# A change to a kernel

A Trainium2 kernel in raw Bass. Each change is traced through the code before it is run; then its result is given, and at the end why.

## The inputs

From the reference program:

~~~python
D_MODEL = 1024
BATCH = 1
SEQ = 256
DEPTH = 1
HEAD_DIM = 128
DSA_HEADS = 4
MOBA_HEADS = 4
IDX_HEADS = 8
IDX_DIM = 64
DSA_TOPK_MAX = 256
MOBA_BLOCK = 256
MOBA_TOPK = 3
D_FF = -(-8 * D_MODEL // 768) * 256
ROPE_THETA = 10000.0
EPS = 1e-6
NEG = -1e30
DSA_Q_BLOCK = 128
MOBA_Q_BLOCK = 32
DSA_W = DSA_HEADS * HEAD_DIM
MOBA_W = MOBA_HEADS * HEAD_DIM
IN_SIZES = (DSA_W, DSA_W, DSA_W, IDX_HEADS * IDX_DIM, IDX_DIM, IDX_HEADS,
            MOBA_W, MOBA_W, MOBA_W, D_MODEL, D_MODEL)
IN_W = sum(IN_SIZES)
N_MOD = 6
DEPTH_2 = 2
N_A_LAYERS = DEPTH_2 // 2
N_B_LAYERS = DEPTH_2 - N_A_LAYERS
D_FF_2 = 2816
CONV_WIDTH = 3
N_HEADS = 16
HEAD_DIM_2 = D_MODEL // N_HEADS
N_KV_GROUPS = 4
HEADS_PER_GROUP = N_HEADS // N_KV_GROUPS
CMP_BLOCK = 32
CMP_STRIDE = 16
CMP_HIDDEN = 4 * HEAD_DIM_2
SEL_BLOCK = 64
N_SELECT = 16
WINDOW = 512
N_BRANCH = 3
N_KV_SLOTS = 6
QUERY_CHUNK = 32
FORCE_SCORE = 1e9
MASK_SCORE = -1e30
_drawn_inputs = setup_inputs
def setup_inputs(seed=0):
    out = dict(first_inputs(seed))
    for name, value in second_inputs(seed + 1).items():
        if name != "x":
            out[name + "_2"] = value
    return out
def setup_inputs(seed=0):
    import zlib
    import numpy as np
    out = dict(_drawn_inputs(seed))
    spreads = {}
    factors = {'g_mix_norm': 3.996,
     'g_ffn_norm': 2.802,
     'g_q_dsa': 8.0,
     'g_k_dsa': 8.0,
     'g_q_moba': 8.0,
     'g_k_moba': 8.0,
     'ffn_norm_2': 4.331,
     'kv_norm_2': 8.0,
     'cmp_pos_2': 3.219,
     'cmp_b1_2': 61.434,
     'k_norm_2': 8.0,
     'q_norm_2': 8.0}
    for name, (base, spread) in spreads.items():
        noise = np.random.default_rng([zlib.crc32(name.encode()), seed]).standard_normal(out[name].shape)
        drawn = base * np.exp(spread * noise) if base else spread * noise
        out[name] = __import__('jax').numpy.asarray(drawn.astype(out[name].dtype))
    for name, factor in factors.items():
        out[name] = (out[name] * factor).astype(out[name].dtype)
    return out
~~~

## The kernel

This version passes the check below. Parts that the changes do not touch are left out, as marked.

~~~python
from contextlib import ExitStack
import numpy as np
import concourse.bass as bass
from concourse import mybir
ALU = mybir.AluOpType
# ... lines 6 to 11 stand in the diff
TT = T // P
D = 1024
KT = D // P
FF = 2816
GC = 256
NJ = FF // GC
UNIT = 2048
RING = 3
EARLY = 6
HD = 128
NH = 4
IH, ID = 8, 64
TOPK = 64
NQ, DH, NG = 16, 64, 4
CB, CS = 32, 16
NC = (T - CB) // CS + 1
# ... lines 28 to 31 left out
C_ID, C_ONE, C_COSH, C_SINH = 0, 128, 256, 512
C_COSI, C_SINI, C_MASK, C_CM, C_CV, C_END = 768, 896, 1024, 1280, 1312, 1344
def constant_table():
# ... lines 35 to 41 left out
        for tt in range(TT):
# ... lines 43 to 48 left out
    for tt in range(TT):
        ok = end[None, :] <= (np.arange(P) + tt * P)[:, None]
# ... lines 51 to 56 stand in the diff
        item = dict(a, kind=kind)
        plan.append(item)
        return item
    def lin(stage, chunk, parts, before_evac=()):
# ... lines 61 to 65 left out
    def tgroup(stage, n, **a):
        return [dict(a, kind="tp", stage=stage, g=g) for g in range(n)]
    def ffn(f, stage, norm):
        add("ffn", f=f, stage=stage, norm=norm, unit=len(units))
        for j in range(NJ + 1):
            if j < NJ:
# ... lines 72 to 77 stand in the diff
            add("square")
# ... lines 79 to 82 left out
    def attention(items):
        steps = []
        for i in range(len(items) + 2):
            s = []
            if i < len(items):
                s += [dict(items[i], kind="qk"), dict(items[i], kind="sm")]
            if 1 <= i <= len(items):
                s.append(dict(items[i - 1], kind="tp", stage="p", g=0))
            if i >= 2:
                s.append(dict(items[i - 2], kind="pv"))
            steps.append(s)
        return steps
    def part(stage, chunk, number, parts, after=(), inside=()):
# ... lines 96 to 104 left out
    def evac(stage, chunk=0):
# ... lines 106 to 190 left out
    plan.extend([dict(kind="tp", stage="kvt", g=g, c=2) for g in range(2)])
# ... lines 192 to 200 left out
    plan.append(dict(kind="tp", stage="hc", g=0, c=1))
    add("cmp", s=1)
    plan.append(dict(kind="tp", stage="kc", g=0))
    norm(7, True)
    lin("qg", 0, 2)
# ... lines 206 to 219 stand in the diff
    ffn(4, "f4", 8)
# ... lines 221 to 226 left out
    for item in plan:
# ... lines 228 to 248 left out
    for item in full:
# ... lines 250 to 262 left out
        elif k in ("lin", "evac"):
# ... lines 264 to 282 left out
        if k == "ffn":
            item["tg"], item["hl"], item["gi"] = number("tg", NJ), number("hl", NJ), number("gi", NJ)
            for u in range(item["have"], min(item["unit"] + 3 * NJ + RING, len(units))):
                unit_raw[u] = len(raw)
# ... lines 287 to 293 stand in the diff
    find, made = {}, {}
    for item in full:
        k, st = item["kind"], item.get("stage")
# ... lines 297 to 303 stand in the diff
            find["unit", st, item["chunk"]] = item["unit"]
        if k == "glu":
# ... lines 306 to 311 left out
    freed = [("raw_done", r[1] + 1) if r[0] == "unit" else ("mod_used_" + r[3], r[4] + 1) for r in raw]
# ... lines 313 to 319 stand in the diff
        return w.rearrange("(k p) n -> p k n", p=P)
# ... lines 321 to 327 left out
        stage, c, part = units[u]
        ks = slice(4 * part, 4 * part + 4)
        if stage in in_at:
# ... lines 331 to 334 left out
        if stage in plain:
# ... lines 336 to 351 left out
    with ExitStack() as ctx:
        def sb(name, shape, dt=F32):
            return ctx.enter_context(nc.sbuf_tensor(name, [P, *shape], dt))
        sems = {}
        def sem(name):
            if name not in sems:
                sems[name] = ctx.enter_context(nc.semaphore(name))
            return sems[name]
# ... lines 360 to 362 left out
        h_hi = sb("h_hi", [KT, T], F32R)
        h_lo = sb("h_lo", [KT, T], F32R)
# ... lines 365 to 369 left out
        const = sb("const", [C_END])
# ... lines 371 to 385 left out
        rq = sb("rq", [2, TT, NH])
        rqn = sb("rqn", [TT, NQ])
        mn = sb("mn", [80])
# ... lines 389 to 394 stand in the diff
        def carve(*shape):
            n = int(np.prod(shape))
            v = arena[:, used[0]:used[0] + n]
            used[0] += n
            assert used[0] <= arena_size, (used[0], arena_size)
            if len(shape) == 1:
                return v
            names = "abcd"[:len(shape)]
            return v.rearrange(f"p ({' '.join(names)}) -> p {' '.join(names)}",
                               **{k: s for k, s in zip(names[1:], shape[1:])})
        s_s = carve(2, T)
        p_s = carve(2, T)
        pt_s = carve(2, T)
# ... lines 408 to 411 left out
        q_t, k_t = carve(NH, T), carve(NH, T)
        early_at.append(used[0])
        v_s = carve(TT, 512)
        qi_t = carve(4, T)
        ki_t = carve(T)
        o1 = carve(TT, D)
# ... lines 418 to 436 left out
        used[0] = base
# ... lines 438 to 440 left out
        b_s = carve(TT, D)
# ... lines 442 to 452 stand in the diff
        w2 = carve(2, 2, DH)
        b1r = carve(2, 256)
# ... lines 455 to 471 stand in the diff
        def mask_of(item):
            if item["b"] == "dsa":
                return mask_d[:, item["tt"], 0:P * (item["tt"] + 1)]
            return const[:, C_MASK + P * (1 - item["tt"]):C_MASK + 2 * P]
        def wait_group(eng, tg):
            eng.wait_ge(sem(f"t_free{tg % 2}"), tg // 2 + 1)
# ... lines 478 to 480 left out
        def wait_pair(eng, pi):
            eng.wait_ge(sem(f"pair_free{pi % 2}"), pair_after[pi])
# ... lines 483 to 501 left out
            def wait(self, n=None):
                self.eng.wait_ge(self.sem, self.count if n is None else n)
            def step(self, ins):
                self(ins)
                self.wait()
# ... lines 507 to 517 left out
                eng.wait_ge(sem("t_done"), find["tg", "mod", m - 2] + 1)
# ... lines 519 to 553 left out
            sp.dma_start(const[:, 0:C_COSH], A["const"][:, 0:C_COSH]).then_inc(sem("const_full"), 16)
# ... lines 555 to 659 left out
        def _(act):
# ... lines 661 to 669 left out
            for item in plan:
# ... lines 671 to 677 left out
                    act.dma_start(const[:, C_COSH:], A["const"][:, C_COSH:]).then_inc(sem("tables_full"), 16)
# ... lines 679 to 691 left out
                if k == "tp":
# ... lines 693 to 699 stand in the diff
                        col = {2: 16, 3: 48, 4: 24, 5: 64, 6: 32, 7: 56, 8: 40}[item["norm"]]
                        for kk in range(2):
                            ins = act.activation(h_hi[:, 2 * g + kk, :], b[:, kk * T:(kk + 1) * T], ACT.Copy,
                                                 scale=cols1[:, col + 2 * g + kk:col + 2 * g + kk + 1])
                        ins.then_inc(sem("hi_t"), 1)
                    elif st == "normf":
# ... lines 706 to 708 left out
                        for kk in range(2):
                            c = 2 * g + kk
# ... lines 711 to 717 stand in the diff
                    elif st in ("qb", "kb", "qa", "ka"):
                        dst = (q_t if st[0] == "q" else k_t)[:, 2 * g:2 * g + 2, :].rearrange("p a b -> p (a b)")
                        act.activation(dst, b[:, :], ACT.Copy).then_inc(free, 1)
                    elif st == "qi":
                        act.activation(qi_t[:, 2 * g:2 * g + 2, :].rearrange("p a b -> p (a b)"), b[:, :], ACT.Copy)\
                           .then_inc(free, 1)
                    elif st == "ki":
                        act.activation(ki_t, b[:, 0:T], ACT.Copy).then_inc(free, 1)
# ... lines 726 to 738 left out
                    elif st == "hc":
                        act.wait_ge(sem("zeros_ready"), 1)
                        bv = b[:, 0:120].rearrange("p (k c) -> p k c", k=2)
                        if item["c"] == 0:
                            act.activation(hc_t, bv, ACT.Copy).then_inc(free, 1)
                        else:
                            for kk in range(2):
                                for hh in range(4):
                                    ins = act.activation(hc_p[:, kk, :, hh, 0:NC],
                                                         bv[:, kk, :].rearrange("p (g n) -> p g n", g=NG), ACT.Copy)
                            ins.then_inc(free, 1)
# ... lines 750 to 756 stand in the diff
                if k == "evac":
                    st, c, pi = item["stage"], item["chunk"], item["pi"]
                    b = [bank[2 * (pi % 2) + tt] for tt in range(TT)]
                    free = sem(f"pair_free{pi % 2}")
# ... lines 761 to 817 left out
                            act.wait_ge(sem("t_done"), find["tg", "qn", (0, 1)] + 1)
# ... lines 819 to 829 left out
                if k == "sm":
# ... lines 831 to 834 left out
                        act.wait_ge(sem("t_done"), find["tg", "p", it - 2] + 1)
                    act.activation(p_s[:, it % 2, 0:n], s_s[:, it % 2, 0:n], ACT.Exp, scale=-1.0,
                                   bias=mn[:, it:it + 1], accum_out=sm[:, it:it + 1]).then_inc(sem("exp_done"), 1)
                if k == "sigmoid":
                    act.wait_ge(sem("o_ready"), 2 * NH * TT)
                    act.dma_start(b_row[0:1, :], A["b_mod"][0:1, 5 * D:6 * D]).then_inc(sem("b_row_full"), 16)
                    for c_ in range(2):
                        wait_pair(act, find["pi", "gb", c_])
# ... lines 843 to 845 left out
                    ins.then_inc(sem("sig_ready"), 1)
# ... lines 847 to 857 stand in the diff
                                   ACT.Copy).then_inc(sem("xp_hi_ready"), 1)
                if k == "glu":
                    if item["j"] == 0:
                        act.wait_ge(sem("rstd_ready"), 4)
                    act.wait_ge(sem("unit_used"), item["unit"] + 2)
# ... lines 863 to 865 left out
                    act.wait_ge(sem("t_done"), item["tg"] + 1)
                    act.activation(v_t[:, 2 * item["j"]:2 * item["j"] + 2, 2:2 + T],
                                   bank[6 + item["tg"] % 2][:, :].rearrange("p (a t) -> p a t", a=2), ACT.Copy)\
                       .then_inc(sem(f"t_free{item['tg'] % 2}"), 1)
# ... lines 870 to 896 left out
                            act.wait_ge(sem("t_done"), tg + 1 + two(1))
# ... lines 898 to 915 left out
        def _(dve):
# ... lines 917 to 950 left out
            for item in plan:
# ... lines 952 to 975 left out
                if k == "tp":
# ... lines 977 to 980 left out
                        dve.wait_ge(sem("t_done"), tg + 1)
# ... lines 982 to 1007 left out
                    if st == "cb":
                        c0 = 2 * g
                        dve.wait_ge(sem("t_done"), tg + 1)
# ... lines 1011 to 1014 left out
                        dve.tensor_tensor(h_lo[:, c0:c0 + 2, :].rearrange("p a b -> p (a b)"), yv, hv.bitcast(F32), ALU.subtract)\
                           .then_inc(free, 1)
                    if st == "p" and item["it"] % 2:
# ... lines 1018 to 1023 stand in the diff
                    dve.wait_ge(sem("v_t_ready"), 1)
                    for kt in (2 * item["g"], 2 * item["g"] + 1):
                        cw = [cols1[:, 72 + 8 * w + kt:73 + 8 * w + kt] for w in range(3)]
                        cv = cv_t[:, kt, :]
# ... lines 1028 to 1030 left out
                if k == "evac":
                    st, c, pi = item["stage"], item["chunk"], item["pi"]
# ... lines 1033 to 1073 left out
                        dve.wait_ge(sem("t_done"), find["tg", before, 1] + 1)
# ... lines 1075 to 1108 left out
                            dve.wait_ge(sem("t_done"), find["tg", "kvt", (1, 1)] + 1)
# ... lines 1110 to 1131 left out
                        dve.scalar_tensor_tensor(sc, rl[:, hh, 0:n], wi[:, item["tt"], h:h + 1], prev, ALU.mult, ALU.add)\
# ... lines 1133 to 1146 left out
                if k == "sm":
                    it, tt = item["it"], item["tt"]
                    n = P * (tt + 1)
# ... lines 1150 to 1183 stand in the diff
                        src = bank[4 + e][:, 0:128].rearrange("p (m n) -> p m n", n=16)[:, :, 0:NC]
                        tick(dve.tensor_tensor(pv[:, :, e, 0:NC], src, r_, ALU.mult))
# ... lines 1186 to 1198 stand in the diff
                    tick.step(dve.tensor_tensor(small[:, 32:48], small[:, 32:48], g0, ALU.mult))
# ... lines 1200 to 1251 left out
                    def step(jb, i=None):
                        two = lambda a: 0 if i is None else a * 2 * i
                        def next_lo(q):
                            u = item["unit"] + (2 + 3 * (jb - 1) if jb else 0) + q + RING
                            if u >= len(units) or u < item["have"]:
                                return
                            lo_split(u, unit_raw[u], two)
                        if jb < NJ:
                            next_lo(0)
                            for tt in range(TT):
                                dve.wait_ge(sem("sg_ready"), 2 * (item["gi"] + jb) + tt + 1 + two(2))
                                dve.scalar_tensor_tensor(glu_a[:, tt, :], bank[tt][:, GC:2 * GC], rstd[:, tt:tt + 1] if f else 1.0,
                                                         glu_s[:, tt, :], ALU.mult, ALU.mult).then_inc(sem("act_ready"), 1)
                            if jb < NJ - 1:
                                for q in ([1, 2] if jb else [1]):
                                    next_lo(q)
                            tg = item["tg"] + jb
                            dve.wait_ge(sem("hi_t"), item["hl"] + jb + 1 + two(1))
                            dve.tensor_tensor(f_lo[:, jb % 2, :, :].rearrange("p a b -> p (a b)"), bank[6 + tg % 2][:, :],
                                              f_hi[:, jb % 2, :, :].rearrange("p a b -> p (a b)").bitcast(F32), ALU.subtract)\
                               .then_inc(sem(f"t_free{tg % 2}"), 1)
                            if jb == NJ - 1:
                                for q in (1, 2):
                                    next_lo(q)
                        else:
                            for nb in range(2):
                                for tt in range(TT):
                                    if 2 * nb + tt < 3:
                                        dve.wait_ge(sem("d_done"), 3 * f + 2 * nb + tt + 1)
                                    else:
                                        dve.wait_ge(sem("unit_used"), item["unit"] + 3 * NJ)
                                    update(tt, nb, bank[2 + 2 * tt + nb][:, :], "half" if f else 1)
# ... lines 1284 to 1295 left out
        def _(pe):
            def free_pairs(item):
                for q, n in enumerate(item["pairs_before"]):
                    if n:
                        pe.wait_ge(sem(f"pair_free{q}"), n)
# ... lines 1301 to 1323 left out
                ins.then_inc(sem("t_done"), 1)
            for item in plan:
                k = item["kind"]
                if k == "init":
                    pe.wait_ge(sem("const_full"), 16)
                    pe.wait_ge(sem("c_full"), 16 * 2)
                    pe.transpose(bank[5][:, 0:KT], rows2[0:KT, :], ident[0:KT, 0:KT]).then_inc(sem("c_t_done"), 1)
                    pe.transpose(bank[4][:, P:P + 56], rows2[0:56, :], ident[0:56, 0:56])
                    pe.wait_ge(sem("rows_full"), 16 * 7)
                    pe.transpose(bank[4][:, 0:P], rows1[:, :], ident).then_inc(sem("init_done"), 1)
                if k == "lin":
                    st, c, part, u, pi = item["stage"], item["chunk"], item["part"], item["unit"], item["pi"]
                    sub, subs = item.get("sub", 0), item.get("subs", 1)
                    pe.wait_ge(sem("raw_done"), u + 1)
                    b = [bank[2 * (pi % 2) + tt] for tt in range(TT)]
# ... lines 1339 to 1344 stand in the diff
                            pe.wait_ge(sem("small_full"), 16 * 4)
                            pe.matmul(b[0][0:60, 0:256], ones[0:1, 0:60], b1r[0:1, c, :], start=True, stop=False)
                        for kk in range(8):
                            kt = 8 * part + kk
                            wv = [r_[:, u % RING, 256 * kk:256 * kk + 256] for r_ in (w_hi, w_lo)]
# ... lines 1350 to 1355 left out
                    single = st in ("ki", "gn", "ba", "bb")
# ... lines 1357 to 1363 stand in the diff
                            first_ = q == 0 and (single or part == 0)
# ... lines 1365 to 1369 left out
                if k == "tp":
# ... lines 1371 to 1374 left out
                        pe.wait_ge(sem("o_ready"), item["outputs"])
# ... lines 1376 to 1384 left out
                    elif st == "mod":
# ... lines 1386 to 1393 left out
                                            start=False, stop=True)
# ... lines 1395 to 1401 stand in the diff
                        elif st == "normf":
                            pe.wait_ge(sem("xn_ready"), 2 * (item["norm"] + 1))
                            src = o1
# ... lines 1405 to 1413 stand in the diff
                            src = sig[:, :, 0, :]
                        for kk in range(2):
                            for tt in range(TT):
                                at = (2 * g + kk) * P
# ... lines 1418 to 1461 left out
                    elif st == "p":
                        pe.wait_ge(sem("exp_done"), item["it"] + 1)
                        if item["it"] >= 2:
# ... lines 1465 to 1470 stand in the diff
                    if item["n"]:
                        pe.wait_ge(sem("rl_ready"), 2 * item["n"])
                    for hh in range(2):
                        r_ = slice(64 * hh, 64 * hh + 64)
                        ins = pe.matmul(bank[4 + hh][:, 0:n], qi_t[r_, pr, tt * P:(tt + 1) * P], ki_t[r_, 0:n], start=True, stop=True)
                    ins.then_inc(sem("ix_done"), 1)
                if k == "qk":
                    it, tt, h = item["it"], item["tt"], item["h"]
# ... lines 1479 to 1514 stand in the diff
                    if item["s"] == 0:
# ... lines 1516 to 1523 left out
                if k == "cs":
                    tt = item["tt"]
                    if tt == 0:
                        wait_group(pe, find["tg", "kc", 0])
                        for g in range(2):
                            wait_group(pe, find["tg", "qn", (1, g)])
# ... lines 1530 to 1549 stand in the diff
                        free_pairs(item)
                    glu_unit(u, 0, item["need"] if item["j"] == 0 else None).then_inc(sem("unit_used"), 1)
# ... lines 1552 to 1555 left out
                    def step(jb, i=None):
                        two = lambda a: 0 if i is None else a * 2 * i
                        u = item["unit"] + (2 + 3 * (jb - 1) if jb else 0)
                        if jb < NJ:
                            need = item["need"] if jb == 0 else None
                            glu_unit(u, 0, need, two).then_inc(sem("unit_used"), 1)
                            glu_unit(u + 1, 1, need, two).then_inc(sem("unit_used"), 1)
                            u += 2
                        if jb > 0:
                            tg = item["tg"] + jb - 1
                            pe.wait_ge(sem("raw_done"), u + 1 + two(3))
                            pe.wait_ge(sem(f"t_free{tg % 2}"), tg // 2 + 1 + (0 if i is None else i))
                            fb = (jb - 1) % 2
                            order = [(nb, tt) for nb in range(2) for tt in range(TT)] if jb == NJ else \
                                    [(nb, tt) for tt in range(TT) for nb in range(2)]
                            if jb == NJ:
                                for n_, (nb, tt) in enumerate(order):
                                    for kk in range(2):
                                        ins = three(bank[2 + 2 * tt + nb][:, :], f_hi[:, fb, kk, tt * P:(tt + 1) * P], f_lo[:, fb, kk, tt * P:(tt + 1) * P],
                                                    w_hi[:, u % RING, D * kk + 512 * nb:D * kk + 512 * nb + 512],
                                                    w_lo[:, u % RING, D * kk + 512 * nb:D * kk + 512 * nb + 512], False, kk == 1)
                                    ins.then_inc(sem("d_done" if n_ < 3 else "unit_used"), 1)
                            else:
                                for kk in range(2):
                                    for nb, tt in order:
                                        ins = three(bank[2 + 2 * tt + nb][:, :], f_hi[:, fb, kk, tt * P:(tt + 1) * P], f_lo[:, fb, kk, tt * P:(tt + 1) * P],
                                                    w_hi[:, u % RING, D * kk + 512 * nb:D * kk + 512 * nb + 512],
                                                    w_lo[:, u % RING, D * kk + 512 * nb:D * kk + 512 * nb + 512], jb == 1 and kk == 0, False)
                                ins.then_inc(sem("unit_used"), 1)
                        if jb < NJ:
                            glu_transposes(item["tg"] + jb, item["gi"] + jb, two, 0 if i is None else i)
# ... lines 1587 to 1599 left out
def kernel(**inputs):
# ... lines 1601 to 1606 left out
    for name in _INS:
        a = _np.ascontiguousarray(inputs[name])
        arrays[f"in_{name}_dram"] = a
        args[name] = nc.dram_tensor(f"in_{name}_dram", a.shape, _mybir.dt.from_np(a.dtype), kind="ExternalInput").ap()
    arrays["const_dram"] = constant_table()
    args["const"] = nc.dram_tensor("const_dram", (P, C_END), F32, kind="ExternalInput").ap()
# ... lines 1613 to 1616 left out
~~~

## The check

Each version is built for the chip and then run in the instruction-level simulator with its race detector on. The run must end, and the outputs must be finite and agree with the reference within bounds. A version can fail by a data race, a semaphore race, a deadlock, NaN or inf, wrong values, a read of memory that it has not written, or a refusal by the build. The simulator fills memory that was never written with NaN and refuses most reads of bytes that still belong to an earlier tile.

## Change 1, to the kernel above

~~~diff
--- before.py
+++ after.py
@@ -6,6 +6,7 @@
 ACT = mybir.ActivationFunctionType
 F32 = mybir.dt.float32
 F32R = mybir.dt.float32r
+BF16 = mybir.dt.bfloat16
 AX = mybir.AxisListType
 P = 128
 T = 256
@@ -51,6 +52,9 @@
         t[:, C_CM + tt * 16:C_CM + tt * 16 + NC] = np.where(ok, 0.0, -NEG)
         t[:, C_CV + tt * 16:C_CV + tt * 16 + NC] = ok
     return t
+NSA_STEPS = [(g, qt) for g in range(NG) for qt in range(TT)]
+def nsa_units(step):
+    return [(br, kt) for br in range(2) for kt in range(NSA_STEPS[step][1] + 1)]
 def make_plan():
     plan, units = [], []
     def add(kind, **a):
@@ -72,6 +76,33 @@
                 units.extend([(stage, j, 0), (stage, j, 1)])
             if j > 0:
                 units.append((stage + "_d", j - 1, 0))
+    def nsa_attention():
+        pairs, unit = 2 * len(NSA_STEPS), 0
+        add("nsa")
+        add("nq", pair=0)
+        add("nmax", pair=0)
+        for i in range(pairs + 4):
+            if i < pairs:
+                add("nexp", pair=i)
+            if 1 <= i <= pairs:
+                add("nscale", pair=i - 1)
+            if i + 1 < pairs:
+                add("nq", pair=i + 1)
+                add("nmax", pair=i + 1)
+            if 1 <= i < 3:
+                add("cs2", tt=i - 1)
+                plan.append(dict(kind="tp", stage="pc", g=0, c=i - 1, tt=i - 1))
+            if i < 2:
+                add("cs", tt=i)
+            if i % 2 == 0 and 2 <= i <= pairs:
+                step = i // 2 - 1
+                for br, kt in nsa_units(step):
+                    plan.append(dict(kind="tp", stage="pn", g=0, c=unit, step=step, br=br, kt=kt, last=(br, kt) == nsa_units(step)[-1]))
+                    unit += 1
+            if i % 2 and 3 <= i <= pairs + 1:
+                add("nv", step=(i - 3) // 2)
+            if i % 2 == 0 and 4 <= i <= pairs + 2:
+                add("nout", step=(i - 4) // 2)
     def norm(n, plain):
         if plain:
             plan.extend(tgroup("norm", 4, norm=n))
@@ -206,14 +237,7 @@
     lin("gn", 0, 1)
     lin("qg", 1, 2, before_evac=tgroup("qn", 2, c=0))
     plan.extend(tgroup("qn", 2, c=1))
-    for tt in range(TT):
-        add("cs", tt=tt)
-        plan.append(dict(kind="tp", stage="pc", g=0, c=tt, tt=tt))
-        add("co_", tt=tt)
-    att = [dict(b=b, h=h, tt=tt) for h in range(NQ) for tt in range(TT) for b in ("sel", "win")]
-    for step in attention(att):
-        plan.extend(step)
-    plan.extend(tgroup("on", 4))
+    nsa_attention()
     for c in range(2):
         lin("wo", c, 2)
     norm(8, True)
@@ -287,7 +311,7 @@
                 raw.append(("unit", u))
         if k == "glu":
             item["tg"], item["gi"] = number("tg"), number("gi")
-        if k in ("ffn", "glu"):
+        if k in ("ffn", "glu", "nsa"):
             item["pairs_before"] = [count.get(f"pair{q}", 0) for q in range(2)]
         if k in ("qk", "sm", "pv") or (k == "tp" and item["stage"] == "p"):
             item["it"] = number("it " + k)
@@ -297,7 +321,9 @@
         if k == "tp":
             key = item["it"] if st == "p" else (item["c"], item["g"]) if "c" in item else item["g"]
             find["tg", st, key] = item["tg"]
-            if st in ("norm", "normf", "o", "merged", "on", "cb"):
+            if st == "pn" and item["last"]:
+                find["tg", "step", item["step"]] = item["tg"]
+            if st in ("norm", "normf", "o", "merged", "cb"):
                 made = dict(made, **{str(2 * item["g"] + q): item["tg"] for q in range(2)})
         if k == "lin":
             find["pi", st, item["chunk"]] = item["pi"]
@@ -313,7 +339,7 @@
     return full, units, raw, unit_raw, find, pair_after, freed
 def turn(r):
     return (r - EARLY) // RING + 1
-PAIRED = ("norm", "normf", "o", "merged", "on")
+PAIRED = ("norm", "normf", "o", "merged")
 def two_block_program(nc, A, out):
     plan, units, raws, unit_raw, find, pair_after, freed = make_plan()
     def rows(w):
@@ -389,6 +415,8 @@
         sm = sb("sm", [80])
         rc = sb("rc", [80])
         top8 = sb("top8", [8])
+        eye_h = sb("eye_h", [P], BF16)
+        mask_h = sb("mask_h", [2, P], BF16)
         arena_size = (nc.sbuf_bytes_remaining() if callable(nc.sbuf_bytes_remaining) else nc.sbuf_bytes_remaining) // 4 - 64
         arena = sb("arena", [arena_size])
         used = [0]
@@ -442,11 +470,8 @@
         used[0] = base
         kv_d_flat = carve(2048)
         kv_d = kv_d_flat.rearrange("p (t s g u d) -> p t s g u d", t=TT, s=2, g=NG, u=2)
+        before_nsa = used[0]
         x2 = carve(2, NG, T)
-        kg = carve(3, DH)
-        kgb = carve(4, DH)
-        kn_t = carve(2, NG, T)
-        vn_s = carve(2, TT, 256)
         kd = carve(TT, NG, 2, DH)
         kp = carve(TT, 256)
         xpf = carve(16, 60)
@@ -455,17 +480,25 @@
         hc = carve(256)
         hc_t = carve(2, 60)
         hc_p = carve(2, NG, 4, 32)
+        used[0] = before_nsa
+        p_n = carve(2, 8, T)
+        pt_n = carve(8, 512)
+        kg = carve(3, DH)
+        kgb = carve(4, DH)
+        kn_t = carve(2, NG, T)
+        vn_s = carve(2, TT, 256)
         kc = carve(2, DH)
         kc_t = carve(60)
         v_bd = carve(NG, 256)
         gn = carve(TT, 48)
         q_n = carve(8, T)
         pqn = kv_d_flat[:, 0:1024].rearrange("p (t n) -> p t n", t=TT)
-        o2 = carve(TT, D)
         pc_s = carve(16, 16)
         pc = carve(NQ, 32)
-        pc_t = kp.rearrange("p a b -> p (a b)").rearrange("p (g q) -> p g q", g=NG)
+        pc_t = arena[:, 0:TT * 512].rearrange("p (t g q) -> p t g q", t=TT, g=NG)
         small = carve(64)
+        mx = small[:, 48:56].rearrange("p (a b) -> p a b", a=2)
+        rqp = carve(TT, NQ)
         ident = const[:, C_ID:C_ID + P]
         ones = const[:, C_ONE:C_ONE + P]
         bank = [ctx.enter_context(nc.psum_tensor(f"bank{b}", [P, 512], F32)) for b in range(8)]
@@ -693,7 +726,7 @@
                     st, tg, g = item["stage"], item["tg"], item["g"]
                     b = bank[6 + tg % 2]
                     if st in PAIRED or st in ("qi", "qb", "kb", "qa", "ka", "ki", "kvt", "qn", "hc", "kc", "pc") or \
-                            (st == "p" and item["it"] % 2 == 0):
+                            (st == "p" and item["it"] % 2 == 0) or (st == "pn" and item["c"] % 2 == 0):
                         act.wait_ge(sem("t_done"), tg + 1)
                     free = sem(f"t_free{tg % 2}")
                     if st == "norm":
@@ -711,7 +744,7 @@
                             ins = act.activation(hf[:, kk, T * (g % 2):T * (g % 2) + T], b[:, kk * T:(kk + 1) * T], ACT.Identity,
                                                  scale=mod_s[:, n, c:c + 1], bias=modc[:, n, c:c + 1])
                         ins.then_inc(sem("hi_t"), 1)
-                    elif st in ("o", "merged", "on"):
+                    elif st in ("o", "merged"):
                         kt = 2 * g
                         act.activation(h_hi[:, kt:kt + 2, :].rearrange("p a b -> p (a b)"), b[:, :], ACT.Copy)\
                            .then_inc(sem("hi_t"), 1)
@@ -750,7 +783,11 @@
                     elif st == "kc":
                         act.activation(kc_t, b[:, 0:60], ACT.Copy).then_inc(free, 1)
                     elif st == "pc":
-                        act.activation(pc_t.rearrange("p a b -> p (a b)"), b[:, :], ACT.Copy).then_inc(free, 1)
+                        act.activation(pc_t[:, item["tt"]].rearrange("p a b -> p (a b)"), b[:, :], ACT.Copy).then_inc(free, 1)
+                    elif st == "pn" and item["c"] % 2 == 0:
+                        if item["step"] >= 2:
+                            act.wait_ge(sem("nv_done"), item["step"] - 1)
+                        act.activation(pt_n[:, item["c"] % 8, :], b[:, :], ACT.Copy).then_inc(free, 1)
                     elif st == "p" and item["it"] % 2 == 0:
                         n = P * (item["tt"] + 1)
                         act.activation(pt_s[:, item["it"] % 2, 0:n], b[:, 0:n], ACT.Copy).then_inc(free, 1)
@@ -847,11 +884,25 @@
                 if k == "cs":
                     act.wait_ge(sem("cs_ready"), item["tt"] + 1)
                     act.activation(pc_s, pc_s, ACT.Exp, scale=-1.0).then_inc(sem("cs_exp"), 1)
-                if k == "co_":
-                    act.wait_ge(sem("cv_done"), item["tt"] + 1)
-                    for a in range(2):
-                        ins = act.activation(o2[:, item["tt"], 512 * a:512 * a + 512], bank[4 + a][:, :], ACT.Copy)
-                    ins.then_inc(sem("oc_ready"), 1)
+                if k == "nexp":
+                    step, half_ = divmod(item["pair"], 2)
+                    g, qt = NSA_STEPS[step]
+                    n = P * (qt + 1)
+                    act.wait_ge(sem("nmax_ready"), item["pair"] + 1)
+                    if half_ == 0 and step >= 2:
+                        act.wait_ge(sem("t_done"), find["tg", "step", step - 2] + 1)
+                    for j in (2 * half_, 2 * half_ + 1):
+                        for br in range(2):
+                            h, c = 4 * g + j, 16 + 8 * step + 2 * j + br
+                            ins = act.activation(p_n[:, step % 2, 2 * j + br, 0:n], bank[j][:, br * n:br * n + n], ACT.Exp,
+                                                 scale=rqp[:, qt, h:h + 1], bias=mn[:, c:c + 1], accum_out=sm[:, c:c + 1])
+                    ins.then_inc(sem("nexp_done"), 1)
+                if k == "nout":
+                    step = item["step"]
+                    g, qt = NSA_STEPS[step]
+                    act.wait_ge(sem("nv_done"), step + 1)
+                    act.activation(h_hi[:, 2 * g:2 * g + 2, qt * P:(qt + 1) * P],
+                                   bank[4 + step % 2][:, 0:T].rearrange("p (m q) -> p m q", m=2), ACT.Copy).then_inc(sem("nout_hi"), 1)
                 if k == "xp":
                     act.wait_ge(sem("xp_full"), item["s"] + 1)
                     act.activation(xp_hi[:, :, :].rearrange("p a b -> p (a b)"), xpf.rearrange("p a b -> p (a b)"),
@@ -1018,6 +1069,11 @@
                         n = P * (item["tt"] + 1)
                         dve.wait_ge(sem("t_done"), tg + 1)
                         dve.tensor_copy(pt_s[:, item["it"] % 2, 0:n], b[:, 0:n]).then_inc(free, 1)
+                    if st == "pn" and item["c"] % 2:
+                        dve.wait_ge(sem("t_done"), tg + 1)
+                        if item["step"] >= 2:
+                            dve.wait_ge(sem("nv_done"), item["step"] - 1)
+                        dve.tensor_copy(pt_n[:, item["c"] % 8, :], b[:, :]).then_inc(free, 1)
                 if k == "conv":
                     wait_group(dve, find["glu tg"])
                     wait_group(dve, find["glu tg"] - 1)
@@ -1150,34 +1206,56 @@
                     dve.wait_ge(sem("qk_done"), it + 1)
                     if it >= 2:
                         dve.wait_ge(sem("exp_done"), it - 1)
-                    if item["b"] in ("dsa", "moba"):
-                        scale = rq[:, 0 if item["b"] == "dsa" else 1, tt, item["h"]:item["h"] + 1]
-                    else:
-                        scale = rqn[:, tt, item["h"]:item["h"] + 1]
+                    scale = rq[:, 0 if item["b"] == "dsa" else 1, tt, item["h"]:item["h"] + 1]
                     dve.tensor_tensor_reduce(s_s[:, it % 2, 0:n], bank[4 + it % 2][:, 0:n], mask_of(item), scale, 3e38,
                                              ALU.add, ALU.min, mn[:, it:it + 1]).then_inc(sem("sm_done"), 1)
                 if k == "pv":
                     it, tt, h = item["it"], item["tt"], item["h"]
                     tick.step(dve.reciprocal(rc[:, it:it + 1], sm[:, it:it + 1]))
                     dve.wait_ge(sem("pv_done"), it + 1)
-                    if item["b"] in ("dsa", "moba"):
-                        at = 512 * (item["b"] == "moba") + HD * h
-                        dve.tensor_scalar(o1[:, tt, at:at + HD], bank[6 + find["tg", "p", it] % 2][:, T:T + HD], rc[:, it:it + 1], None, ALU.mult)\
-                           .then_inc(sem("o_ready"), 1)
-                    else:
-                        j = 1 + (item["b"] == "win")
-                        if item["b"] == "sel" and it == 16:
-                            dve.wait_ge(sem("oc_ready"), 2)
-                        gcol = gn[:, tt, 3 * h + j:3 * h + j + 1]
-                        tick.step(dve.tensor_tensor(rc[:, it:it + 1], rc[:, it:it + 1], gcol, ALU.mult))
-                        ov = o2[:, tt, DH * h:DH * h + DH]
-                        dve.scalar_tensor_tensor(ov, bank[6 + find["tg", "p", it] % 2][:, T:T + DH], rc[:, it:it + 1], ov, ALU.mult, ALU.add)\
-                           .then_inc(sem("o_ready"), 1)
+                    at = 512 * (item["b"] == "moba") + HD * h
+                    dve.tensor_scalar(o1[:, tt, at:at + HD], bank[6 + find["tg", "p", it] % 2][:, T:T + HD], rc[:, it:it + 1], None, ALU.mult)\
+                       .then_inc(sem("o_ready"), 1)
+                if k == "nsa":
+                    tick(dve.tensor_copy(eye_h[:, :], ident))
+                    for br in range(2):
+                        tick(dve.tensor_copy(mask_h[:, br, :], const[:, C_MASK + P:C_MASK + 2 * P]))
+                    tick.wait()
+                    dve.tensor_scalar(rqp[:, :, :], rqn[:, :, :], -1.0, None, ALU.mult).then_inc(sem("nsa_ready"), 1)
+                if k == "nmax":
+                    step, half_ = divmod(item["pair"], 2)
+                    g, qt = NSA_STEPS[step]
+                    n, c = P * (qt + 1), 16 + 8 * step + 4 * half_
+                    m = mx[:, item["pair"] % 2, :].rearrange("p (j b) -> p j b", j=2)
+                    for q in range(2):
+                        dve.wait_ge(sem("nq_done"), 2 * item["pair"] + q + 1)
+                        tick(dve.tensor_reduce(m[:, q, :], bank[2 * half_ + q][:, 0:2 * n].rearrange("p (b n) -> p b n", b=2), AX.X, ALU.max))
+                    tick.wait()
+                    r_ = rqn[:, qt, 4 * g + 2 * half_:4 * g + 2 * half_ + 2].unsqueeze(2).to_broadcast([P, 2, 2])
+                    dve.tensor_tensor(mn[:, c:c + 4].rearrange("p (j b) -> p j b", j=2), m, r_, ALU.mult).then_inc(sem("nmax_ready"), 1)
+                if k == "nscale":
+                    step, half_ = divmod(item["pair"], 2)
+                    g, qt = NSA_STEPS[step]
+                    n, c = P * (qt + 1), 16 + 8 * step + 4 * half_
+                    dve.wait_ge(sem("nexp_done"), item["pair"] + 1)
+                    if item["pair"] == 0:
+                        wait_pair(dve, find["pi", "gn", 0])
+                    tick.step(dve.reciprocal(rc[:, c:c + 4], sm[:, c:c + 4]))
+                    gate = gn[:, qt, :].rearrange("p (h j) -> p h j", j=3)[:, 4 * g + 2 * half_:4 * g + 2 * half_ + 2, 1:3]
+                    r3 = rc[:, c:c + 4].rearrange("p (j b) -> p j b", j=2)
+                    tick.step(dve.tensor_tensor(r3, r3, gate, ALU.mult))
+                    pv = p_n[:, step % 2, 4 * half_:4 * half_ + 4, 0:n]
+                    dve.tensor_tensor(pv, pv, rc[:, c:c + 4].unsqueeze(2).to_broadcast([P, 4, n]), ALU.mult).then_inc(sem("nscale_done"), 1)
+                if k == "nout":
+                    step = item["step"]
+                    g, qt = NSA_STEPS[step]
+                    dve.wait_ge(sem("nout_hi"), step + 1)
+                    at = slice(qt * P, (qt + 1) * P)
+                    dve.tensor_tensor(h_lo[:, 2 * g:2 * g + 2, at], bank[4 + step % 2][:, 0:T].rearrange("p (m q) -> p m q", m=2),
+                                      h_hi[:, 2 * g:2 * g + 2, at].bitcast(F32), ALU.subtract).then_inc(sem("nout_done"), 1)
                 if k == "cs":
                     tt = item["tt"]
                     dve.wait_ge(sem("cs_done"), tt + 1)
-                    if tt:
-                        dve.wait_ge(sem("t_done"), find["tg", "pc", (0, 0)] + 1)
                     pv = pc_s.rearrange("p (m e) n -> p m e n", e=2)
                     for e in range(2):
                         r_ = rqn[:, tt, :].rearrange("p (m e) -> p m e", e=2)[:, :, e].unsqueeze(2).to_broadcast([P, 8, NC])
@@ -1186,13 +1264,18 @@
                     tick.wait()
                     v = pc_s[:, :, 0:NC]
                     cm = const[:, C_CM + 16 * tt:C_CM + 16 * tt + NC].unsqueeze(1).to_broadcast([P, NQ, NC])
-                    cv = const[:, C_CV + 16 * tt:C_CV + 16 * tt + NC].unsqueeze(1).to_broadcast([P, NQ, NC])
                     tick.step(dve.tensor_tensor(v, v, cm, ALU.add))
                     tick.step(dve.tensor_reduce(small[:, 0:NQ], v, AX.X, ALU.min))
                     tick.step(dve.memset(pc_s[:, :, NC:16], 0.0))
                     dve.tensor_tensor(v, v, small[:, 0:NQ].unsqueeze(2).to_broadcast([P, NQ, NC]), ALU.subtract)\
                        .then_inc(sem("cs_ready"), 1)
+                if k == "cs2":
+                    tt = item["tt"]
+                    v = pc_s[:, :, 0:NC]
+                    cv = const[:, C_CV + 16 * tt:C_CV + 16 * tt + NC].unsqueeze(1).to_broadcast([P, NQ, NC])
                     dve.wait_ge(sem("cs_exp"), tt + 1)
+                    if tt:
+                        dve.wait_ge(sem("t_done"), find["tg", "pc", (0, 0)] + 1)
                     tick.step(dve.tensor_reduce(small[:, 16:32], v, AX.X, ALU.add))
                     tick.step(dve.reciprocal(small[:, 32:48], small[:, 16:32]))
                     g0 = gn[:, tt, :].rearrange("p (h j) -> p h j", j=3)[:, :, 0]
@@ -1339,6 +1422,8 @@
                     if part == 0 and sub == 0:
                         if item["pair_before"]:
                             pe.wait_ge(sem(f"pair_free{pi % 2}"), item["pair_before"])
+                        if st == "wo":
+                            pe.wait_ge(sem("nexp_done"), 2 * len(NSA_STEPS))
                     if st == "cm":
                         pe.wait_ge(sem("xp_ready"), c + 1)
                         if part == 0:
@@ -1357,7 +1442,9 @@
                     for q, kt in enumerate(kts):
                         if q * subs // len(kts) != sub:
                             continue
-                        if kt % 2 == 0:
+                        if kt % 2 == 0 and st == "wo":
+                            pe.wait_ge(sem("nout_done"), kt + 2)
+                        elif kt % 2 == 0:
                             wait_group(pe, item["need"][str(kt)])
                         wv = [r_[:, u % RING, n * q:n * q + n] for r_ in (w_hi, w_lo)]
                         for tt in range(TT):
@@ -1395,7 +1482,7 @@
                         else:
                             for q in range(4):
                                 ins = pe.matmul(b[:, q:q + 1], a[:, q * P:(q + 1) * P], ones[:, 0:1], start=True, stop=True)
-                    elif st in ("norm", "normf", "o", "merged", "on"):
+                    elif st in ("norm", "normf", "o", "merged"):
                         if st == "norm":
                             pe.wait_ge(sem("x_ready"), 4 * xu[item["norm"]] - (2 if g < 2 else 0))
                             src = x
@@ -1405,9 +1492,6 @@
                         elif st == "o":
                             pe.wait_ge(sem("o_ready"), 16)
                             src = o1
-                        elif st == "on":
-                            pe.wait_ge(sem("o_ready"), 80)
-                            src = o2
                         else:
                             for c_ in range(2):
                                 wait_pair(pe, find["pi", "bb", c_])
@@ -1465,6 +1549,11 @@
                             pe.wait_ge(sem("o_ready"), item["it"] - 1)
                         for kk in range(item["tt"] + 1):
                             ins = pe.transpose(b[:, kk * P:(kk + 1) * P], p_s[:, item["it"] % 2, kk * P:(kk + 1) * P], ident)
+                    elif st == "pn":
+                        pe.wait_ge(sem("nscale_done"), 2 * item["step"] + 2)
+                        for j in range(4):
+                            ins = pe.transpose(b[:, j * P:(j + 1) * P],
+                                               p_n[:, item["step"] % 2, 2 * j + item["br"], item["kt"] * P:(item["kt"] + 1) * P], ident)
                     ins.then_inc(sem("t_done"), 1)
                 if k == "ix":
                     n, tt, pr = P * (item["tt"] + 1), item["tt"], item["pair"]
@@ -1479,36 +1568,22 @@
                     n = P * (tt + 1)
                     if it == 0:
                         pe.wait_ge(sem("rl_ready"), 16)
-                    if it == 16:
-                        pe.wait_ge(sem("oc_ready"), 2)
                     if it >= 2:
                         pe.wait_ge(sem("sm_done"), it - 1)
                     if it in (0, 8):
                         for st in ("qb", "kb") if it == 0 else ("qa", "ka"):
                             for g in range(2):
                                 wait_group(pe, find["tg", st, g])
-                    if item["b"] in ("dsa", "moba"):
-                        lhs, rhs = q_t[:, h, tt * P:(tt + 1) * P], k_t[:, h, 0:n]
-                    else:
-                        r_ = slice(64 * (h % 2), 64 * (h % 2) + 64)
-                        br = 0 if item["b"] == "sel" else 1
-                        lhs, rhs = q_n[r_, h // 2, tt * P:(tt + 1) * P], kn_t[r_, br, h // 4, 0:n]
+                    lhs, rhs = q_t[:, h, tt * P:(tt + 1) * P], k_t[:, h, 0:n]
                     pe.matmul(bank[4 + it % 2][:, 0:n], lhs, rhs, start=True, stop=True).then_inc(sem("qk_done"), 1)
                 if k == "pv":
                     it, tt, h = item["it"], item["tt"], item["h"]
                     wait_group(pe, find["tg", "p", it])
-                    if item["b"] in ("dsa", "moba"):
-                        if it in (0, 8):
-                            wait_pair(pe, find["pi", "vb" if it == 0 else "va", 0])
-                        wv = lambda kk: v_s[:, kk, HD * h:HD * h + HD]
-                        w_ = HD
-                    else:
-                        br = 0 if item["b"] == "sel" else 1
-                        wv = lambda kk: vn_s[:, br, kk, DH * (h // 4):DH * (h // 4) + DH]
-                        w_ = DH
+                    if it in (0, 8):
+                        wait_pair(pe, find["pi", "vb" if it == 0 else "va", 0])
                     for kk in range(tt + 1):
-                        ins = pe.matmul(bank[6 + find["tg", "p", it] % 2][:, T:T + w_], pt_s[:, it % 2, kk * P:(kk + 1) * P], wv(kk),
-                                        start=kk == 0, stop=kk == tt)
+                        ins = pe.matmul(bank[6 + find["tg", "p", it] % 2][:, T:T + HD], pt_s[:, it % 2, kk * P:(kk + 1) * P],
+                                        v_s[:, kk, HD * h:HD * h + HD], start=kk == 0, stop=kk == tt)
                     ins.then_inc(sem("pv_done"), 1)
                 if k == "cmp":
                     wait_group(pe, find["tg", "hc", (item["s"], 0)])
@@ -1530,20 +1605,55 @@
                         pe.wait_ge(sem("v_bd_ready"), 1)
                         pe.wait_ge(sem("kc_ready"), 1)
                     else:
-                        pe.wait_ge(sem("oc_ready"), tt)
+                        pe.wait_ge(sem("cs_ready"), tt)
                     for h in range(NQ):
                         r_ = slice(64 * (h % 2), 64 * (h % 2) + 64)
                         g = h // 4
                         ins = pe.matmul(bank[4 + h % 2][:, 16 * (h // 2):16 * (h // 2) + NC], q_n[r_, h // 2, tt * P:(tt + 1) * P],
                                         kc_t[r_, NC * g:NC * g + NC], start=True, stop=True)
                     ins.then_inc(sem("cs_done"), 1)
-                if k == "co_":
-                    tt = item["tt"]
-                    wait_group(pe, find["tg", "pc", (tt, 0)])
-                    for g in range(NG):
-                        ins = pe.matmul(bank[4 + g // 2][:, 256 * (g % 2):256 * (g % 2) + 256], pc_t[:, g, :], v_bd[:, g, :],
-                                        start=True, stop=True)
-                    ins.then_inc(sem("cv_done"), 1)
+                if k == "nsa":
+                    free_pairs(item)
+                    pe.wait_ge(sem("nsa_ready"), 1)
+                    for c in range(1, 3):
+                        for g in range(2):
+                            wait_group(pe, find["tg", "kvt", (c, g)])
+                if k == "nq":
+                    step, half_ = divmod(item["pair"], 2)
+                    g, qt = NSA_STEPS[step]
+                    n = P * (qt + 1)
+                    if half_ == 0 and qt == 0:
+                        wait_group(pe, find["tg", "qn", (g // 2, g % 2)])
+                    if item["pair"] >= 2:
+                        pe.wait_ge(sem("nexp_done"), item["pair"] - 1)
+                    for j in (2 * half_, 2 * half_ + 1):
+                        r_ = slice(64 * (j % 2), 64 * (j % 2) + 64)
+                        pe.matmul(bank[j][:, 0:2 * n].rearrange("p (b n) -> p b n", b=2), q_n[r_, 2 * g + half_, qt * P:(qt + 1) * P],
+                                  kn_t[r_, :, g, 0:n], start=True, stop=False)
+                    for j in (2 * half_, 2 * half_ + 1):
+                        pe.matmul(bank[j][:, 0:2 * n].rearrange("p (b n) -> p b n", b=2)[:, :, n - P:n], eye_h[:, :], mask_h[:, :, :],
+                                  start=False, stop=True).then_inc(sem("nq_done"), 1)
+                if k == "nv":
+                    step = item["step"]
+                    g, qt = NSA_STEPS[step]
+                    b = bank[4 + step % 2]
+                    if step == 0:
+                        pe.wait_ge(sem("cs_ready"), 2)
+                    if step >= 2:
+                        pe.wait_ge(sem("nout_done"), step - 1)
+                    wait_group(pe, find["tg", "pc", (qt, 0)])
+                    last = find["tg", "step", step]
+                    units_ = nsa_units(step)
+                    unit0 = sum(len(nsa_units(i)) for i in range(step))
+                    for n_, (br, kt) in enumerate(units_):
+                        wait_group(pe, last - len(units_) + 1 + n_)
+                        pt = pt_n[:, (unit0 + n_) % 8, :].rearrange("p (m e q) -> p m e q", m=2, e=2)
+                        for e in range(2):
+                            pe.matmul(b[64 * e:64 * e + 64, 0:T].rearrange("p (m q) -> p m q", m=2), vn_s[:, br, kt, DH * g:DH * g + DH],
+                                      pt[:, :, e, :], start=n_ == 0, stop=False)
+                    for m in range(2):
+                        ins = pe.matmul(b[:, m * P:(m + 1) * P], v_bd[:, g, m * P:(m + 1) * P], pc_t[:, qt, g, :], start=False, stop=m == 1)
+                    ins.then_inc(sem("nv_done"), 1)
                 if k == "glu":
                     u, gi = item["unit"], item["gi"]
                     if item["j"] == 0:
~~~

### Trace

1. Hunks in order.
 - BF16 name; `NSA_STEPS` (8 steps of (g, qt)) and `nsa_units` (2 units for qt 0, 4 for qt 1).
 - `nsa_attention()` replaces cs/pc/co_, the sel/win attention and the "on" transposes.
 - `pairs_before` also for "nsa"; `find["tg","step",s]`; "on" leaves `made` and `PAIRED`.
 - `eye_h`, `mask_h` in bf16; the arena is re-carved (`p_n`, `pt_n`, `rqp`, `mx`; `o2` gone; `pc_t` at `arena[:, 0:1024]`).
 - ACT: pc and pn evacuation, `nexp`, `nout`. DVE: pn evacuation, `nsa`, `nmax`, `nscale`, `nout`, cs split into cs/cs2.
 - PE: wo waits, pn transposes, `nsa`, `nq`, `nv`; banks 0-3 for scores, 4/5 for outputs, 6/7 for transposes.

2. Space. In words from `base`, the old layout is 2048 (kv_d) + 2048 + 192 + 256 + 2048 + 1024 + 1024 + 512 + 960 + 256 + 512 + 256 + 120 + 1024, then 128 + 60 + 1024 + 96 + 2048 + 2048 + 256 + 512 + 64 = 18516. The new one is 2048 + 4096 + 4096 + 192 + 256 + 2048 + 1024 + 128 + 60 + 1024 + 96 + 2048 + 256 + 512 + 64 + 32 = 17980. The two bf16 tensors take 768 B, or 192 words, from the arena, and this section shrinks by 536. The peaks of other sections stand in omitted lines, so no total can be formed for them.

3. Does the overlay clobber live data? From `before_nsa`: x2 0-2048, kd to 3072, kp to 3584, xpf to 4544, w2 to 4800, b1r to 5312, hc to 5568, hc_t to 5688, hc_p to 6712. `p_n` is 0-4096 and `pt_n` 4096-8192, so kg, kn_t, vn_s and everything after lie above 8192 and overlap none of the old temporaries. The first `p_n` write waits `nmax_ready`, which follows `nq`, which follows the PE waits on "kvt" c = 1, 2. The first `pt_n` write waits `t_done` of a pn transpose, issued after all cmp matmuls on PE, whose matmuls complete in program order. When w2, b1r and the zero fills are loaded at their shifted places stands in omitted lines.

4. `pc_t` moves to the words of `s_s` and `p_s` (512 each). Their users are sm and p transposes, which now exist only for the first block's its 0..15. With "sel"/"win" gone no printed line touches them during NSA.

5. Score matmul. `q_n[r_, 2 * g + half_, ...]` with h = 4g+j gives h//2 = 2g+half and h%2 = j%2: agreed. The rhs is [64, 2, n], at most 512 columns: one bank. The mask matmul takes eye_h [128,128] and mask_h [128,2,128], both bf16, into the last P columns of each branch with `start=False`; the bits there were set by the first matmul, so it adds. Identity times a mask of 0 or a huge negative has no NaN term. Row-tile rule: j even and j odd use different row halves but different banks; the mask matmul uses all rows.

6. Sign. `C_CM` adds `-NEG` after multiplying by `rqn`, and the row statistic is a min, so `rqn` is negative. `rqp` = -rqn; `mn` = max·rqn; exp(rqp·x + mn) is the shifted softmax. Are mn, sm and rc big enough? c tops at 16+56+4+4 = 80: exactly `[80]`. The order 2j+br matches between nmax, nexp, `p_n` and the gate slice `1:3`.

7. Banks 0-3. `free_pairs(item)` waits out all earlier evacuations. nq of pair p waits `nexp_done` ≥ p-1, that is pair p-2, the same banks. DVE reads bank 2·half after `nq_done` 2p+1 while PE masks bank 2·half+1: a different bank. ACT reads only after `nmax_ready`. At the end wo waits `nexp_done` 16 = 2·8 pairs.

8. Walk for deadlock. PE: nq0, nq1, cs0, nq2 (nexp 1), pc0, cs1, nq3 (nexp 2), pc1, pn 0, 1, nq4, nv0. DVE: nmax0, nmax1, cs0, nscale0, nmax2, cs2(0), cs1, nscale1, nmax3, cs2(1). ACT: nexp0, nexp1 around cs0, pc0, cs1, nexp2, pc1. cs2(0) needs cs_exp 1, from ACT at i=0, which needs cs_ready 1, from DVE at i=0. PE cs1 needs cs_ready 1, already given. cs2(1) needs `t_done` of pc0, issued at i=1. Nothing points forward.

9. `pc_s` and `pc`. cs(1) overwrites `pc_s` after cs2(0) on the same DVE queue, and cs2(0) had waited for the ACT exp. The wait on the pc transpose moved from cs to cs2; cs itself touches `pc_s` and `small[0:16]`, while cs2 is where the printed sums and gate go. The tail writing `pc` is omitted; it now sits under cs2 with tt, v and cv all defined there.

10. `p_n` reuse: step 2 (pair 4) waits `t_done` of step 0's last pn, issued at i=2, before i=4. PE transposes wait `nscale_done` 2s+2, both halves. DVE in-place scaling waits `nexp_done`, and steps its reciprocal and gate through tick.

11. `pt_n` slots by unit: step 0: 0,1; step 1: 2-5; step 2: 6,7; step 3: units 8-11 in slots 0-3; step 5: slots 6,7,0,1; step 7: units 20-23 in slots 4-7. Step 3 waits `nv_done` 2, freeing steps 0 and 1. Step 5 waits 4, freeing steps 2 and 3. Step 7 waits 6, freeing steps 4 and 5, owners of 12-15. nv of s-2 is issued at i = 2s-1, before pn of s at 2s+2: no cycle. The evacuation parity gives each group exactly one `free` increment: ACT for even c, DVE for odd.

12. nv. e=0 writes partitions 0-63 with start and e=1 writes 64-127. The Trainium skill's PSUM page says first_mm clears the bank only over the quadrants written, so the second start spares the first half. Head j = 2m+e goes to partition 64e, column block m; the v_bd matmul with m gives heads 2m, 2m+1 on the same partitions, adding with `start=False` over set bits. Start partition 64 is a legal column tile by the tensor engine page. Only the last v_bd half carries stop; the PSUM page says last_mm has no effect.

13. Banks 4/5: nv0 waits `cs_ready` 2, after DVE's last read of the cs scores; nv of s ≥ 2 waits `nout_done` s-1, the same bank's reader. nout: ACT to h_hi, then DVE via `nout_hi`, so the two readers never meet. Then wo needs `nout_done` ≥ kt+2 = 2g+2 at even kt, both q tiles of group g; kt = 2g+m holds dims (4g+2m+e)·64+d, the right rows.

14. Removed waits. `oc_ready` guarded qk, PE cs and the o2 sums, all removed or replaced by `cs_ready`. `o_ready` now ends at 16, and sigmoid wants 2·NH·TT = 16. `gn` is first read in nscale pair 0, which now waits its pair. vn_s is written in omitted evacuation code; nv runs behind `nsa_ready`, the pair waits and ACT's groups.

15. Weighing: no printed line leads to a fault. The riskiest access is `p_n`/`pt_n` over the compression buffers, closed by `nmax_ready` before the `p_n` writes and by `t_done` before each pn copy. What remains is unseen: arena headroom elsewhere, shifted early loads, leftover uses of `o2`. The forecast is that the version passes.

Verdict before the run: it passes the check (chance of passing: 77 in 100).

### Result

The version passed the check. It also gave the right result on a Trainium2 chip.

## Why change 1 passed

A near version failed with a data race:

~~~text
RaceCondition: Single-core race (core 0)
WRITE(arena) without proper synchronization with prior op WRITE(arena) which is Activation instruction #594, but this WRITE is only synchronized with Activation instructions through #593.
Prior Instruction I-2337 : ACT Activation wait:S[cs_ready]>=1 out=[dt.float32@arena_set+18652:[[20160, 128], [1, 256]]] in=[dt.float32@arena_set+18652:[[20160, 128], [1, 256]], 0, -1, 0] func=ActivationFunctionType.Exp  update:S[cs_exp]++1
[cut]
~~~

From that version to this one:

~~~diff
--- before.py
+++ after.py
@@ -90,9 +90,9 @@
                 add("nq", pair=i + 1)
                 add("nmax", pair=i + 1)
-            if i < 2:
-                add("cs", tt=i)
             if 1 <= i < 3:
                 add("cs2", tt=i - 1)
                 plan.append(dict(kind="tp", stage="pc", g=0, c=i - 1, tt=i - 1))
+            if i < 2:
+                add("cs", tt=i)
             if i % 2 == 0 and 2 <= i <= pairs:
                 step = i // 2 - 1
~~~

The easiest break is `pc_s`, 256 words used in place by two engines. ACT runs `act.activation(pc_s, pc_s, ACT.Exp, scale=-1.0)`, and the next DVE `cs` writes the same words. In the earlier kernel one `cs` body ended with the `cs_exp` wait and the reads, so the next `cs` followed them. The split moves that wait into `cs2`, so plan order must do the ordering. At i = 1 this version adds `cs2` for tt 0 before `cs` for tt 1; `dve.wait_ge(sem("cs_exp"), tt + 1)` then asks for 1 ahead of the overwrite.

The near version adds `cs` first. `cs_done` comes from PE, which had not waited for the Exp, and `cs_ready` 1 precedes the Exp, so nothing holds DVE back until the Exp is complete. The message names the tt 0 Exp (`S[cs_ready]>=1`, `S[cs_exp]++1`, 256 elements). It does not name the later write, which is likely the first `tensor_tensor` into `pc_s` in `cs` for tt 1. Being synchronized through #593 fits `nscale` of pair 0, whose `nexp_done` wait covers the activation likely just before the Exp. `cs2` for tt 0 would also have read overwritten scores there (not run). The deciding rule, that an overwrite needs a wait that covers the other engine's last access, comes from the message and the code.

The trace in hindsight. The forecast was right. Step 9 decided it: "cs(1) overwrites `pc_s` after cs2(0) on the same DVE queue, and cs2(0) had waited for the ACT exp", which is exactly the order the near version lacked; step 8's walk has that order too. The sums 18516, 17980, 536 and 192 recount, as do the `pt_n` slots, the column top 80 and `nout_done` 2g+2. Step 15 ranked `p_n`/`pt_n` as riskiest, while the near failure lay in `pc_s`. Steps 2, 3, 9 and 14 leaned on left-out lines: arena peaks, the shifted loads, the tail of `cs2`, and the evacuation writing `vn_s`. The pass settles those doubts, with leftover uses of `o2`, for the simulator; the right chip result agrees.

To carry over. When one body that hands a buffer to another engine and waits for it back is split into two plan items, check in the emitted order that the item holding the wait precedes the next item that overwrites that buffer.
